# A change to a kernel

A Trainium2 kernel in raw Bass. Each change is traced through the code before it is run; then its result is given, and at the end why.

## The inputs

From the reference program:

~~~python
D_MODEL = 2048
BATCH = 1
SEQ = 256
DEPTH = 1
GLA_HEADS = 4
GLA_DK = 256
GLA_DV = 512
GLA_GATE_RANK = 16
GLA_GATE_TEMP = 16.0
GLA_CHUNK = 64
DSA_HEADS = 16
DSA_HEAD_DIM = 128
IDX_HEADS = 16
IDX_DIM = 64
DSA_TOPK = 256
DSA_QBLOCK = 128
MEM_LEN = 256
XATTN_HEADS = 4
XATTN_HEAD_DIM = D_MODEL // XATTN_HEADS
PEER_HEADS = 8
PEER_NKEYS = 128
PEER_NEXPERTS = PEER_NKEYS * PEER_NKEYS
PEER_KEY_DIM = 256
PEER_HALF = PEER_KEY_DIM // 2
PEER_TOPK = 16
PEER_BLOCK = 64
ROPE_THETA = 10000.0
RMS_EPS = 1e-6
IN_WIDTHS = (
    GLA_HEADS * GLA_DK,
    GLA_HEADS * GLA_DK,
    GLA_HEADS * GLA_DV,
    GLA_HEADS * GLA_DV,
    GLA_GATE_RANK,
    DSA_HEADS * DSA_HEAD_DIM,
    DSA_HEAD_DIM,
    DSA_HEAD_DIM,
    IDX_HEADS * IDX_DIM,
    IDX_DIM,
    IDX_HEADS,
    D_MODEL,
    D_MODEL,
)
IN_DIM = sum(IN_WIDTHS)
kernel_name = "hybrid_gla_dsa_peer_block"
_drawn_inputs = setup_inputs
def setup_inputs(seed: int = 0) -> dict:
    key = jax.random.key(seed)
    ks = jax.random.split(key, 24)
    f32 = jnp.float32
    D = D_MODEL
    L = DEPTH
    def nrm(k, shape, scale):
        return jax.random.normal(k, shape, f32) * scale
    def gain(k, shape):
        return 1.0 + 0.02 * jax.random.normal(k, shape, f32)
    return {
        "x": nrm(ks[0], (BATCH, SEQ, D), 1.0),
        "mem": nrm(ks[1], (BATCH, MEM_LEN, D), 1.0),
        "positions": jnp.broadcast_to(jnp.arange(SEQ, dtype=jnp.int32), (BATCH, SEQ)),
        "norm_mix_g": gain(ks[2], (L, D)),
        "w_in": nrm(ks[3], (L, D, IN_DIM), D ** -0.5),
        "gla_gate_w2": nrm(ks[4], (L, GLA_GATE_RANK, GLA_HEADS * GLA_DK), GLA_GATE_RANK ** -0.5),
        "gla_gate_b": nrm(ks[5], (L, GLA_HEADS * GLA_DK), 0.1),
        "gla_head_norm_g": gain(ks[6], (L, GLA_HEADS, GLA_DV)),
        "w_proj_gla": nrm(ks[7], (L, GLA_HEADS * GLA_DV, D), (GLA_HEADS * GLA_DV) ** -0.5),
        "w_proj_dsa": nrm(ks[8], (L, DSA_HEADS * DSA_HEAD_DIM, D), (DSA_HEADS * DSA_HEAD_DIM) ** -0.5),
        "w_out": nrm(ks[9], (L, D, D), D ** -0.5),
        "norm_x_g": gain(ks[10], (L, D)),
        "norm_mem_g": gain(ks[11], (L, D)),
        "w_xq": nrm(ks[12], (L, D, XATTN_HEADS * XATTN_HEAD_DIM), D ** -0.5),
        "w_xk": nrm(ks[13], (L, D, XATTN_HEADS * XATTN_HEAD_DIM), D ** -0.5),
        "w_xv": nrm(ks[14], (L, D, XATTN_HEADS * XATTN_HEAD_DIM), D ** -0.5),
        "w_xo": nrm(ks[15], (L, XATTN_HEADS * XATTN_HEAD_DIM, D), (XATTN_HEADS * XATTN_HEAD_DIM) ** -0.5),
        "norm_ffn_g": gain(ks[16], (L, D)),
        "peer_wq": nrm(ks[17], (L, D, PEER_HEADS * PEER_KEY_DIM), D ** -0.5),
        "peer_sub_keys": nrm(ks[18], (L, PEER_HEADS, 2, PEER_NKEYS, PEER_HALF), PEER_HALF ** -0.5),
        "peer_u": nrm(ks[19], (L, PEER_NEXPERTS, D), D ** -0.5),
        "peer_v": nrm(ks[20], (L, PEER_NEXPERTS, D), 0.5),
        "norm_final_g": gain(ks[21], (D,)),
    }
def setup_inputs(seed=0):
    import zlib
    import numpy as np
    out = dict(_drawn_inputs(seed))
    spreads = {}
    factors = {'gla_head_norm_g': 2.787,
     'norm_x_g': 4.819,
     'norm_mem_g': 3.886,
     'norm_final_g': 7.622,
     'norm_ffn_g': 5.867}
    for name, (base, spread) in spreads.items():
        noise = np.random.default_rng([zlib.crc32(name.encode()), seed]).standard_normal(out[name].shape)
        drawn = base * np.exp(spread * noise) if base else spread * noise
        out[name] = jnp.asarray(drawn.astype(out[name].dtype))
    for name, factor in factors.items():
        out[name] = (out[name] * factor).astype(out[name].dtype)
    return out
~~~

## The kernel

This version passes the check below. Parts that the changes do not touch are left out, as marked.

~~~python
from contextlib import ExitStack, contextmanager
import numpy as np
import concourse.bass as bass
from concourse import mybir
F32 = mybir.dt.float32
F32R = mybir.dt.float32r
I32 = mybir.dt.int32
U32 = mybir.dt.uint32
ALU = mybir.AluOpType
ACT = mybir.ActivationFunctionType
AX = mybir.AxisListType
P = 128
T = 256
TT = T // P
D = 2048
# ... lines 16 to 25 left out
PEER_H, NKEYS, PTOP = 8, 128, 16
GROUPS = TT * PEER_H
RING = 8
BATCH = 4
VCOLS = D // 2
LATE = (GROUPS - 2, GROUPS - 1)
EARLY = LATE[0]
LATE_UNIT = 32
# ... lines 34 to 72 left out
def constants():
# ... lines 74 to 76 left out
    for n, m in enumerate(LEVELS):
# ... lines 78 to 88 left out
        self.eng, self.sem, self.apart, self.base, self.n = eng, sem, apart, 0, 0
# ... lines 90 to 115 left out
def hybrid_block(nc, a):
    ctx = ExitStack()
    sems = {}
    def sem(name):
        if name not in sems:
            sems[name] = ctx.enter_context(nc.semaphore(name))
        return sems[name]
    base = (nc.sbuf_base + 63) // 64 * 64
    K = 1024
    def sb(name, shape, at, dt=F32):
        return nc.alloc_sbuf_tensor_at("b_" + name, [P] + list(shape), dt, offset=base + int(at))[:]
    RAW, HI, LO, ACTV, ATTN, HT, SCR, MRG, WRK, SML = (0, 32 * K, 48 * K, 64 * K, 96 * K, 128 * K, 144 * K, 160 * K,
# ... lines 128 to 134 left out
    att_lo = sb("att_lo", [KT, T], ATTN + 16 * K, F32R)
    hT = sb("hT", [KT, T], HT)
    scr = sb("scr", [KT, T], SCR)
    merged = sb("merged", [KT, T], MRG)
    xN = sb("xN", [TT, D], MRG)
    kcT = sb("kcT", [KT, T], MRG)
    vcN = sb("vcN", [TT, D], WRK)
    memN = sb("memN", [TT, D], SCR)
    memT = sb("memT", [KT, T], WRK)
    SMALLW = 3 * P + IDX_H + RANK
    ROWS = DH + IDX_H + RANK
    small_w = sb("small_w", [KT, SMALLW], ATTN)
    cos_d, sin_d, cos_i, sin_i = (sb(n, [T], WRK + k * K) for k, n in enumerate(("cos_d", "sin_d", "cos_i", "sin_i")))
    kiT = sb("kiT", [T], WRK + 4 * K)
    kdT = sb("kdT", [T], WRK + 5 * K)
    vdN = sb("vdN", [TT, DH], WRK + 6 * K)
    score = sb("score", [3 * P], WRK + 7 * K)
    sel_work = sb("sel_work", [3 * P], WRK + 8.5 * K)
    keep = sb("keep", [3 * P], WRK + 10 * K)
    relu = sb("relu", [2, 3 * P], WRK + 11.5 * K)
    idx_w = sb("idx_w", [TT, IDX_H], WRK + 14.5 * K)
    top8 = sb("top8", [8], WRK + 14.75 * K)
    pos_i = sb("pos_i", [T], WRK + 7 * K, I32)
    pos_f = sb("pos_f", [T], WRK + 8 * K)
    angle = sb("angle", [T], WRK + 9 * K)
    turns = sb("turns", [T], WRK + 10 * K)
    qbuf = sb("qbuf", [2, 2, T], SCR)
    swap = sb("swap", [2, T], SCR + 4 * K)
    rot = sb("rot", [2, T], SCR + 6 * K)
    probs = sb("probs", [4, 3, P], SCR + 8 * K)
    cum = sb("cum", [2 * GLA_H, T], WRK)
    attn = sb("attn", [3, P], WRK + 8 * K)
    decay = [sb(f"decay{n}", [2, T], WRK + (9.5 + 2 * n) * K) for n in range(2)]
    osq = sb("osq", [4, T], WRK + 9.5 * K)
    gz = sb("gz", [8, T], SCR)
    ge = sb("ge", [8, T], SCR + 8 * K)
    qg = sb("qg", [2, T], SCR)
    kg = sb("kg", [2, T], SCR + 2 * K)
    onorm = sb("onorm", [4, T], SCR)
    vg = sb("vg", [TT, DV], SCR + 4 * K)
    swish = sb("swish", [4, T], SCR + 8 * K)
    zlev = [sb("zlev0", [2, T], SCR + 12 * K), sb("zlev1", [2, T], SCR + 14 * K), sb("zlev2", [2, T], WRK + 13.5 * K)]
    qx = sb("qx", [2, 4, T], SCR)
    px = sb("px", [2, TT, T], SCR + 8 * K)
    pxT = sb("pxT", [2, TT, T], SCR + 12 * K)
    hN = sb("hN", [TT, D], WRK)
    xnN = sb("xnN", [TT, D], HT)
    skN = sb("skN", [2 * PEER_H, P], MRG)
    skT = sb("skT", [2 * PEER_H, P], MRG + 8 * K)
    qp = sb("qp", [2, 2, T], MRG)
    sims = sb("sims", [GROUPS, 2, NKEYS], SCR)
    R = MRG + 4 * K
    sc = sb("sc", [2, NKEYS], R)
    sc2 = sb("sc2", [2, NKEYS], R + K)
    cand = sb("cand", [PTOP, PTOP], R + 2 * K)
    cand2 = sb("cand2", [PTOP, PTOP], R + 3 * K)
    u_ring = sb("u_ring", [RING, D], ACTV)
    u_first = sb("u_first", [RING // 2, D], RAW)
    spread = sb("spread", [TT, NKEYS, P], RAW)
    late_row = [sb(f"late_row{n}", [D], RAW + n * 64 * K) for n in range(2)]
    late_sum = sb("late_sum", [D], RAW + 8 * K)
    row_hot = sb("row_hot", [RING, NKEYS], MRG)
    col_hot = sb("col_hot", [SPREAD, NKEYS], MRG + 8 * K)
    e_hi = sb("e_hi", [2, BATCH, T], MRG, F32R)
# ... lines 199 to 205 stand in the diff
    ones = sb("ones", [T], s1)
    gains = sb("gains", [G_ROWS], s1 + K)
    g_low = sb("g_low", [T], s1 + K + 384)
    rstd = sb("rstd", [T], s1 + 2 * K + 384)
    masked = sb("masked", [TT, P], s1 + 3 * K + 384)
    sg = sb("sg", [2, 2, T], s1 + 4 * K + 384)
    low_rows = sb("low_rows", [TT, RANK], s1 + 5 * K + 384)
    gain_rows = sb("gain_rows", [P], s1 + 4 * K + 384)
    w2 = sb("w2", [GLA_H * DK], WRK + 11.5 * K)
    isel_all = sb("isel_all", [2, GROUPS * PTOP], s1 + 4 * K + 384)
    w_all = sb("w_all", [GROUPS * PTOP], s1 + 6 * K + 384)
    turned = sb("turned", [3, T], SML + 4 * C_MASK)
    onehot = sb("onehot", [PTOP, PTOP], s1)
    idx_all = sb("idx_all", [GROUPS * PTOP], s1 + K + 384, U32)
    gates_all = sb("gates_all", [GROUPS * PTOP], s1 + 2 * K + 384)
    s0 = s1 + 3 * K + 384
    tv = sb("tv", [2, PTOP], s0)
    ti = sb("ti", [2, PTOP], s0 + 128, U32)
    tif = sb("tif", [2, PTOP], s0 + 256)
    cv = sb("cv", [PTOP], s0 + 384)
    ci = sb("ci", [PTOP], s0 + 448, U32)
    cpart = sb("cpart", [2, PTOP], s0 + 512, U32)
    cpartf = sb("cpartf", [2, PTOP], s0 + 640)
    s2 = s1 + 8 * K + 384
    negmax = sb("negmax", [8], s2)
    psums = sb("psums", [8], s2 + 32)
    prec = sb("prec", [8], s2 + 64)
    gsum = sb("gsum", [8], s2 + 96)
    stat = sb("stat", [8], s2 + 128)
    egate = sb("egate", [PTOP], s2 + 160)
    dots = sb("dots", [PTOP], s2 + 224)
    gelu = sb("gelu", [PTOP], s2 + 288)
    stage_place = sb("stage_place", [3, SPREAD], s2 + 672)
    late_dots = sb("late_dots", [4], s2 + 864)
    stage_idx = sb("stage_idx", [4, PTOP], s2 + 416, U32)
    assert base + s2 + 880 <= nc.sbuf_usable_end
    ident = consts[:, C_IDENT:C_IDENT + P]
    def const(n):
        return consts[:, n:n + 1]
    def mask(n):
        return consts[:, C_MASK + n * P:C_MASK + (n + 1) * P]
    bank = [nc.alloc_psum_tensor(f"bank{n}", [P, 512], F32)[:] for n in range(8)]
    proj = [bank[c].rearrange("p (n t) -> p n t", n=2) for c in range(2)]
    w_landed = [sem(f"w_landed{s}") for s in range(2 * UQ)]
    w_high = sem("w_high")
    w_split = sem("w_split")
    units_used = sem("units_used")
    bank_free = [sem(f"bank_free{c}") for c in range(2)]
    def unit(p, c, q=0):
        return 8 * p + 4 * c + q
    def halves(x, m):
        return x.rearrange("p a (n s m) -> p (a n) s m", s=2, m=m)
    def load_pair(sp, apart, p, sources):
        for c, (w, col) in enumerate(sources):
            rows = w.rearrange("(q k p) n -> q p k n", q=UQ, p=P)
            for q in range(UQ):
                apart(w_split, unit(p, c, q) - 2 * UQ + 1)
                sp.dma_start(raw[:, UQ * c + q], rows[q][:, :, bass.ds(col, CH)]).then_inc(w_landed[UQ * c + q], 16)
    def split_high(act, p, c):
        for q in range(UQ):
            act.wait_ge(w_landed[UQ * c + q], p * 16 + 16)
            wait(act, units_used, unit(p, c, q) - UQ + 1)
            act.activation(w_hi[:, q], raw[:, UQ * c + q], ACT.Copy).then_inc(w_high, 1)
    def split_low(dve, p, c):
        for q in range(UQ):
            dve.wait_ge(w_high, unit(p, c, q) + 1)
            dve.tensor_tensor(w_lo[:, q], raw[:, UQ * c + q], w_hi[:, q].bitcast(F32), ALU.subtract).then_inc(w_split, 1)
    def multiply(pe, p, c, hi, lo, tokens_out=False, operand=None):
        wait(pe, bank_free[c], p)
        for q in range(UQ):
            pe.wait_ge(w_split, unit(p, c, q) + 1)
            if operand is not None:
                operand_ready(pe, operand, q + 1)
            for n in range(2):
                for k in range(UK):
                    kt = UK * q + k
                    for t, (x, w) in enumerate(((hi, w_hi), (lo, w_hi), (hi, w_lo))):
# ... lines 283 to 286 left out
                        mm = pe.matmul(proj[c][:, n], lhs, rhs, start=(q == 0 and n == 0 and k == 0 and t == 0),
                                       stop=(q == UQ - 1 and k == UK - 1 and t == 2), skip_group_check=True)
# ... lines 289 to 291 left out
    def evacuating(eng, split, p, evac, last=False):
        split(eng, p, 1)
        evac(p, 0)
        if not last:
# ... lines 296 to 343 left out
    def operand_low(eng, tag, src, hi, lo, pool=False, quarters=range(4)):
        for q in quarters:
            if (q in LOW_BY_POOL[tag]) == pool:
                eng.wait_ge(sem("operand_high"), nth(OPERANDS, tag, 4) + q + 1)
                s = slice(4 * q, 4 * q + 4)
                eng.tensor_tensor(lo[:, s], src[:, s], hi[:, s].bitcast(F32), ALU.subtract
# ... lines 350 to 357 left out
        before = nth(TURNED, tag, 8)
# ... lines 359 to 366 left out
        before = nth(TURNED, tag, 8)
# ... lines 368 to 371 left out
    def row_tile(k, first=False):
# ... lines 373 to 389 left out
    def _(sp):
# ... lines 391 to 401 left out
        def stream(first, lo, hi, w, col=0):
# ... lines 403 to 415 left out
        for first, name in ((XK, "w_xk"), (WO, "w_out"), (XV, "w_xv"), (XQ, "w_xq"), (XO, "w_xo"), (PQ, "peer_wq")):
            stream(first, 0, 4, square(name))
        sp.wait_ge(sem("dotted"), PEER_H * PTOP)
        sp.wait_ge(sem("seeded"), 1)
        v_rows = a["peer_v"][0]
        def load_values(b, first=False):
            for n in range(4 * BATCH):
                if not (first and n < 4):
                    apart(sem("v_split"), b * 4 * BATCH + (n - 3))
                rows = v_rows[bass.ds(b * 2 * BATCH * P + n // 2 * P, P)]
                sp.dma_start(v_raw[n % 4], rows[:, n % 2 * VCOLS:(n % 2 + 1) * VCOLS]).then_inc(v_landed[n % 4], 16)
        load_values(0, first=True)
        with sp.Fori(1, NKEYS // (2 * BATCH)) as b:
            load_values(b)
        sp.wait_ge(sem("v_split"), 2 * NKEYS - 2)
# ... lines 431 to 438 left out
    def _(pool):
        apart = Apart(pool, sem("keep_ready"))
        def drop_hidden(out, in_, fill, done):
            pool.affine_select(out=out[:, 0:P], in_=in_[:, 0:P], compare_op=ALU.is_ge, fill=fill, base=0,
                               pattern=[[-1, P]], channel_multiplier=1)
            pool.affine_select(out=out[:, P:3 * P], in_=in_[:, P:3 * P], compare_op=ALU.is_ge, fill=fill, base=P,
                               pattern=[[-1, T]], channel_multiplier=1).then_inc(done, 1)
# ... lines 446 to 463 left out
        def gather_rows(g, slot, early=False, chunk=None):
# ... lines 465 to 469 left out
            for k in range(PTOP):
# ... lines 471 to 481 left out
                if chunk is not None and k % 4 == 3:
# ... lines 483 to 486 left out
        def mark_places(c, before, count=SPREAD, part=None):
# ... lines 488 to 494 left out
            for k in range(count) if part is None else range(4 * part, 4 * part + 4):
# ... lines 496 to 520 left out
        for n, g in enumerate(LATE):
# ... lines 522 to 526 left out
        def split_weights(b, slot):
            if b > 1:
                apart(sem("v_used"), (b - 1) * 2 * BATCH)
            w = spread[:, :, b * BATCH:(b + 1) * BATCH].rearrange("p a i t -> p i a t")
            hi, lo = (x[:, slot].rearrange("p i (a t) -> p i a t", a=TT) for x in (e_hi, e_lo))
            pool.tensor_copy(hi, w).then_inc(sem("e_high"), 1)
            apart(sem("e_high"), b)
            pool.tensor_tensor(lo, w, hi.bitcast(F32), ALU.subtract).then_inc(sem("e_split"), 1)
        pool.wait_ge(sem("spread_copied"), T // 4)
        first = LATE_UNIT // (2 * BATCH)
# ... lines 537 to 553 left out
        for b in range(first + 25, NKEYS // BATCH):
            split_weights(b, b % 2)
    @block.scalar
    def _(act):
# ... lines 558 to 574 left out
        for n, tab in enumerate((sin_d, cos_d, sin_i, cos_i)):
            act.wait_ge(sem("angles"), n + 1)
            act.activation(tab, tab, ACT.Sin).then_inc(sem("tables"), 1)
        def swap_halves(src, w, done):
# ... lines 579 to 581 left out
            ins.then_inc(done, 1)
# ... lines 583 to 597 left out
        def dsa_exp(j, par):
            for hh in range(2):
                n = 2 * par + hh
                act.wait_ge(sem("dsa_max"), j * 2 + hh + 1)
                for t, (lo, hi) in enumerate(((0, 1), (1, 3))):
# ... lines 603 to 644 left out
        def gate_step(first, gate_evac=sigmoid_gate):
# ... lines 646 to 773 left out
                    cross_copy_turned(h - 1)
            evacuating(act, split_high, XQ + h, evac)
        cross_exp(XH - 1)
        cross_high(XH - 2)
        cross_copy_turned(XH - 1)
        cross_high(XH - 1)
        run(XO, 0, 4, nothing)
        act.wait_ge(bank_free[1], PQ)
        squares(act, "h3", hT, (0, 2))
        for j in range(8):
            act.wait_ge(sem("rows_turned"), j + 1)
            act.activation(hN[:, j // 4, (j % 4) * 512:(j % 4 + 1) * 512], bank[2 + j % 4], ACT.Copy).then_inc(sem("h_rows"), 1)
        norm_root(act, "h3")
        operand_high(act, "h3", scr, att_hi)
        for n in range(4):
            act.wait_ge(sem("keys_turned"), n + 1)
            act.activation(skT[:, 4 * n:4 * n + 4], bank[2 + n].rearrange("p (g n) -> p g n", g=4), ACT.Copy
                           ).then_inc(sem("keys_ready"), 1)
        split_high(act, PQ, 1)
        operand_ready(act, "h3")
        for t in range(TT):
            act.wait_ge(sem("h_rows"), 8)
            act.activation(scr.rearrange("p k t -> p (k t)")[:, t * D:(t + 1) * D], hN[:, t], ACT.Square,
                           accum_out=gsum[:, t:t + 1]).then_inc(sem("row_squares"), 1)
        act.wait_ge(sem("row_squares"), 2)
        act.activation(stat[:, 0:2], gsum[:, 0:2], ACT.Sqrt, scale=1.0 / D, bias=const(EPSC)).then_inc(sem("row_root"), 1)
        def peer_pair(p, i, last=False):
            def evac(p, c):
                multiplied(act, p, c)
                wait(act, sem("peer_scored"), i * 2 - 2 + c + 1)
                act.activation(qp[:, c], proj[c], ACT.Copy).then_inc(bank_free[c], 1)
            if i > 0:
                split_high(act, p, 1)
            evac(p, 0)
            if not last:
                split_high(act, p + 1, 0)
            evac(p, 1)
            for c in range(2):
                act.wait_ge(sem("peer_scored"), i * 2 + c + 1)
                view = bank[2 + c].rearrange("p (s t n) -> p s t n", s=2, t=TT)
                for t in range(TT):
                    dst = sims[:, bass.ds(i * 2 + (t * PEER_H + c), 1)].rearrange("p g s n -> p (g s) n")
                    ins = act.activation(dst, view[:, :, t], ACT.Copy)
                ins.then_inc(sem("sims_ready"), 1)
        act.wait_ge(sem("keys_ready"), 4)
        def gate_exp(g):
            act.wait_ge(sem("cands_ready"), g + 1)
            act.activation(egate, cv, ACT.Exp, bias=stat[:, 4:5], accum_out=stat[:, 5:6]).then_inc(sem("gate_exped"), 1)
        def spread_out(c, t):
            for m in range(SPREAD // 4):
                act.wait_ge(sem("token_spread"), c * SPREAD + 4 * m + 4)
                act.activation(spread[:, t, :, bass.ds(c * SPREAD + (4 * m - t * P), 4)].rearrange("p i t -> p t i"),
                               bank[m % 2].rearrange("p (t i) -> p t i", t=4),
                               ACT.Copy).then_inc(sem("spread_copied"), 1)
        def turned_tables(t):
            act.wait_ge(sem("tables_in_bank"), t + 1)
            act.activation(turned[:, :, t * P:(t + 1) * P], bank[0][:, 0:3 * P].rearrange("p (n t) -> p n t", n=3), ACT.Copy
                           ).then_inc(sem("tables_turned"), 1)
        def expert_gelu(g):
            act.wait_ge(sem("dotted"), g * PTOP + PTOP)
            wait(act, sem("weights_ready"), g)
            act.activation(gelu, dots, ACT.Gelu_apprx_tanh).then_inc(sem("gelu_ready"), 1)
        def values_high(at, steps, first=False):
            for n in steps:
                act.wait_ge(v_landed[n % 4], at * 16 + (n // 4 + 1) * 16)
                if not (first and n < 2):
                    act.wait_ge(sem("v_high_used"), at * 4 + (n - 1))
                act.activation(v_hi[:, n % 2], v_raw[n % 4], ACT.Copy).then_inc(sem("v_high"), 1)
        peer_pair(PQ, 0)
        peer_pair(PQ + 1, 1)
        gate_exp(0)
        peer_pair(PQ + 2, 2)
        gate_exp(1)
        peer_pair(PQ + 3, 3, last=True)
        expert_gelu(0)
        gate_exp(2)
        gate_exp(3)
        with act.Fori(1, 8) as g:
            expert_gelu(g)
            gate_exp(g + 3)
        turned_tables(0)
        with act.Fori(8, EARLY - 1) as g:
            expert_gelu(g)
            gate_exp(g + 3)
            spread_out(g - 8, 0)
        expert_gelu(EARLY - 1)
        spread_out(EARLY - 1 - 8, 0)
        for c in range(ALONE, PEER_H):
            spread_out(c, 0)
        turned_tables(1)
        with act.Fori(8, GROUPS - 1) as c:
            spread_out(c, 1)
        values_high(0, range(2), first=True)
        spread_out(GROUPS - 1, 1)
        act.wait_ge(sem("spread_copied"), T // 4)
        act.activation(e_hi[:, 0].rearrange("p i (a t) -> p i a t", a=TT),
                       spread[:, :, 0:BATCH].rearrange("p a i t -> p i a t"), ACT.Copy).then_inc(sem("first_high"), 1)
        values_high(0, range(2, 16), first=True)
        values_high(4, range(16))
        for phase in range(4):
            with act.Fori(0, 4) as i:
                values_high(i * 3 + (LATE_UNIT // 4 + 12 * phase), range(12))
            if phase % 2 == 0:
                act.wait_ge(sem("late_dots"), 2 * phase + 4)
                act.activation(gelu, dots, ACT.Gelu_apprx_tanh).then_inc(sem("gelu_ready"), 1)
        with act.Fori(14, 16) as b:
            values_high(b * 4, range(16))
        for n in (0, 1, 4, 5, 2, 3, 6):
            act.wait_ge(sem("v_used"), 2 * NKEYS - 1 + n % 4 // 2)
            ins = act.activation(hN[:, n // 4, n % 4 * 512:(n % 4 + 1) * 512], bank[n], ACT.Square, accum_out=gsum[:, n:n + 1])
        ins.then_inc(sem("out_squares"), 1)
        act.wait_ge(sem("out_summed"), 1)
        act.activation(stat[:, 6:8], stat[:, 6:8], ACT.Sqrt, scale=1.0 / D, bias=const(EPSC)).then_inc(sem("out_root"), 1)
    @block.tensor
    def _(pe):
        pe.wait_ge(sem("consts_landed"), 16)
        for half in range(2):
            pe.wait_ge(sem(f"x_landed{half}"), 16)
            turn_in(pe, "x", xN, range(4 * half, 4 * half + 4))
        pe.wait_ge(sem("gains_landed"), 16 * 7)
        pe.transpose(bank[7][:, 0:G_ROWS], gain_rows[0:G_ROWS], ident[0:G_ROWS, 0:G_ROWS]).then_inc(sem("gains_turned"), 1)
        pe.wait_ge(sem("ones_ready"), 1)
        norm_sum(pe, "x")
        pe.wait_ge(sem("small_landed"), 16 * 6)
        pe.wait_ge(sem("copied_in"), 8)
        pe.wait_ge(sem("gains_ready"), 1)
        def small(out, lhs, rhs):
            for k in range(KT):
                normed(pe, "x", k // 4 + 1)
                mm = pe.matmul(out, lhs(k), rhs(k), start=(k == 0), stop=(k == KT - 1))
            return mm
        small(bank[2][:, 0:T], lambda k: small_w[:, k, 0:P], lambda k: scr[:, k]).then_inc(sem("small_done"), 1)
        small(bank[3][:, 0:T], lambda k: small_w[:, k, P:2 * P], lambda k: scr[:, k]).then_inc(sem("small_done"), 1)
# ... lines 907 to 941 left out
        def dsa_values(j, par):
            for hh in range(2):
# ... lines 944 to 946 left out
                pe.matmul(b[:, 0:T], vdN[:, 0], probs[:, n, 0:2], start=True, stop=False, skip_group_check=True)
                pe.matmul(b[:, P:T], vdN[:, 1], probs[:, n, 2], start=False, stop=True, skip_group_check=True
# ... lines 949 to 988 left out
        def gla_head(h):
# ... lines 990 to 1015 left out
            for e in range(4):
                b, o = bank[6 + e // 2], (e % 2) * T
                pe.matmul(b[:, o:o + T], vg[:, 0, e * P:(e + 1) * P], attn[:, 0:2], start=True, stop=False,
                          skip_group_check=True)
                mm = pe.matmul(b[:, o + P:o + T], vg[:, 1, e * P:(e + 1) * P], attn[:, 2], start=False, stop=True,
                               skip_group_check=True)
# ... lines 1022 to 1044 left out
        def run(first, lo, hi, hi_op, lo_op, tokens_out=False):
# ... lines 1046 to 1099 left out
        def turn_rows(steps):
            for j in steps:
                if j >= 4:
                    pe.wait_ge(sem("h_rows"), j - 3)
                t = j // 4
                for k in range(4):
                    mm = pe.transpose(bank[2 + j % 4][:, k * P:(k + 1) * P], hT[:, (j % 4) * 4 + k, t * P:(t + 1) * P], ident)
                mm.then_inc(sem("rows_turned"), 1)
        turn_rows(range(8))
        norm_sum(pe, "h3")
        for g in range(2 * PEER_H):
            if g % 4 == 0:
                pe.wait_ge(sem("h_rows"), 5 + g // 4)
            mm = pe.transpose(bank[2 + g // 4][:, (g % 4) * P:(g % 4 + 1) * P], skN[:, g], ident)
            if g % 4 == 3:
                mm.then_inc(sem("keys_turned"), 1)
        def peer_pair(i):
            for c in range(2):
                multiply(pe, i + PQ, c, att_hi, att_lo, operand="h3" if isinstance(i, int) else None)
            if isinstance(i, int):
                pe.wait_ge(sem("keys_ready"), 4)
            for c in range(2):
                pe.wait_ge(bank_free[c], i + PQ + 1)
                wait(pe, sem("sims_ready"), i * 2 + c - 1)
                for s in range(2):
                    for t in range(TT):
                        o = (s * TT + t) * NKEYS
                        mm = pe.matmul(bank[2 + c][:, o:o + NKEYS], qp[:, c, s, t * P:(t + 1) * P],
                                       skT[:, bass.ds(i * 4 + 2 * c + s, 1)].rearrange("p g n -> p (g n)"), start=True, stop=True)
                mm.then_inc(sem("peer_scored"), 1)
        peer_pair(0)
        with pe.Fori(1, 4) as i:
            peer_pair(i)
        def turn_tables(t):
            pe.wait_ge(sem("weights_ready"), min((t + 1) * PEER_H, EARLY))
            wait(pe, sem("spread_copied"), t * P // 4)
            for n, src in enumerate((isel_all[:, 0], isel_all[:, 1], w_all)):
                mm = pe.transpose(bank[0][:, n * P:(n + 1) * P], src[:, t * P:(t + 1) * P], ident)
            mm.then_inc(sem("tables_in_bank"), 1)
            pe.wait_ge(sem("tables_turned"), t + 1)
        def spread_weights(c, first=False, shared=False):
            for k in range(SPREAD):
                if k % 4 == 0 and not (first and k < 8):
                    pe.wait_ge(sem("spread_copied"), c * (SPREAD // 4) + (k // 4 - 1))
                if not shared:
                    pe.wait_ge(sem("places_marked"), c * SPREAD + k + 1)
                elif k < PLACES:
                    pe.wait_ge(sem("places_marked"), c * PLACES + (ALONE * (SPREAD - PLACES) + k + 1))
                elif k % 4 == 0:
                    pe.wait_ge(sem("more_places"), c * ((SPREAD - PLACES) // 4) + ((k - PLACES) // 4 + 1 - ALONE * (SPREAD - PLACES) // 4))
                if shared:
                    pe.wait_ge(sem("rows_ready"), c * SPREAD + (k + 1 - ALONE * SPREAD))
                else:
                    pe.wait_ge(sem("rows_marked"), c * SPREAD + k + 1)
                pe.matmul(bank[k // 4 % 2][:, k % 4 * P:(k % 4 + 1) * P], col_hot[:, k], row_hot[:, k % RING], start=True,
                          stop=True).then_inc(sem("token_spread"), 1)
        def seed(banks):
            for n in banks:
                mm = pe.matmul(bank[n], ident, hN[:, n // 4, n % 4 * 512:(n % 4 + 1) * 512], start=True, stop=False,
                               skip_group_check=True)
            return mm
        def values(b, first=False, last=False):
            for n in range(4 * BATCH):
                if first and n == 0:
# ... lines 1164 to 1178 stand in the diff
        turn_tables(0)
        spread_weights(0, first=True)
        with pe.Fori(1, ALONE) as c:
            spread_weights(c)
        with pe.Fori(ALONE, PEER_H) as c:
            spread_weights(c, shared=True)
        turn_tables(1)
# ... lines 1186 to 1192 stand in the diff
        pe.wait_ge(sem("late_used"), 4 * PTOP)
        for n in range(4):
            pe.matmul(bank[4 + n], ident, late_sum[:, n * 512:(n + 1) * 512], start=False, stop=False, skip_group_check=True)
        values(NKEYS // (2 * BATCH) - 1, last=True)
    @block.vector
    def _(dve):
        link = Chain(dve, sem("vector_step"), Apart(dve, sem("ones_ready")))
        dve.memset(ones, 1.0).then_inc(sem("ones_ready"), 1)
        dve.wait_ge(sem("copied_in"), 8)
        squares(dve, "x", hT, (1, 3), on_activation=False)
        sum_tiles(dve, "x")
        dve.wait_ge(sem("gains_ready"), 1)
        norm_scale(dve, link, "x", hT, G_MIX)
        operand_low(dve, "x", scr, act_hi, act_lo)
        split_low(dve, 0, 0)
        dve.wait_ge(sem("gains_landed"), 16 * 7)
        link(dve.tensor_copy(pos_f, pos_i))
        for inv, sin_t, cos_t in ((INV_D, sin_d, cos_d), (INV_I, sin_i, cos_i)):
            link(dve.tensor_scalar(angle, pos_f, const(inv), None, ALU.mult))
            for tab, shift in ((sin_t, 0.0), (cos_t, 0.25)):
                link(dve.tensor_scalar(turns, angle, 1.0 / (2 * np.pi), shift, ALU.mult, ALU.add))
                link(dve.tensor_scalar(turns, turns, ROUND, None, ALU.add))
                link(dve.tensor_scalar(turns, turns, ROUND, None, ALU.subtract))
                link(dve.scalar_tensor_tensor(out=tab, in0=turns, scalar=-TWO_PI_1, in1=angle, op0=ALU.mult, op1=ALU.add))
                link(dve.scalar_tensor_tensor(out=tab, in0=turns, scalar=-TWO_PI_2, in1=tab, op0=ALU.mult, op1=ALU.add))
                link(dve.scalar_tensor_tensor(out=tab, in0=turns, scalar=-TWO_PI_3, in1=tab, op0=ALU.mult, op1=ALU.add))
                link(dve.tensor_scalar(tab, tab, shift * 2 * np.pi, PI, ALU.add, ALU.min))
                dve.tensor_scalar(tab, tab, -PI, None, ALU.max).then_inc(sem("angles"), 1)
        dve.wait_ge(sem("tables"), 4)
        for tab, sgn in ((sin_d, SGN_D), (sin_i, SGN_I)):
            link(dve.tensor_scalar(tab, tab, const(sgn), None, ALU.mult))
        def rope(src, n, cos_t, sin_t, out, done, bank_done=None):
            wide = [P, n, T]
            ins = dve.tensor_tensor(rot[:, 0:n], src, cos_t.unsqueeze(1).broadcast_to(wide), ALU.mult)
            if bank_done is not None:
                ins.then_inc(bank_done, 1)
            link(dve.tensor_tensor(swap[:, 0:n], swap[:, 0:n], sin_t.unsqueeze(1).broadcast_to(wide), ALU.mult))
            dve.tensor_tensor(out, rot[:, 0:n], swap[:, 0:n], ALU.add).then_inc(done, 1)
        dve.wait_ge(sem("small_swapped"), 1)
        rope(bank[2][:, 0:T].unsqueeze(1), 1, cos_i, sin_i, kiT.unsqueeze(1), sem("small_roped"))
        dve.wait_ge(sem("small_swapped"), 2)
        rope(bank[3][:, 0:T].unsqueeze(1), 1, cos_d, sin_d, kdT.unsqueeze(1), sem("small_roped"))
        def index_add(s):
            if s == 0:
                dve.wait_ge(sem("small_copied"), 1)
            for h in range(4 * s, 4 * s + 4):
                dve.wait_ge(sem("idx_relued"), h + 1)
                wait(dve, sem("idx_added"), h)
                for t, (lo, hi) in enumerate(((0, P), (P, 3 * P))):
                    w = idx_w[:, t, h:h + 1]
                    if h == 0:
                        ins = dve.tensor_scalar(score[:, lo:hi], relu[:, 0, lo:hi], w, None, ALU.mult)
                    else:
                        ins = dve.scalar_tensor_tensor(out=score[:, lo:hi], in0=relu[:, h % 2, lo:hi], scalar=w,
                                                       in1=score[:, lo:hi], op0=ALU.mult, op1=ALU.add)
                ins.then_inc(sem("idx_added"), 1)
        def select():
            dve.wait_ge(sem("hidden_dropped"), 1)
            for lo, hi in ((0, P), (P, 3 * P)):
                if lo == P:
                    split_low(dve, DQ + 1, 0)
                for _ in range(TOPK // 8):
                    link(dve.max(top8, sel_work[:, lo:hi]))
                    link(dve.match_replace(sel_work[:, lo:hi], top8, sel_work[:, lo:hi], TAKEN))
            dve.tensor_scalar(score, sel_work, 2 * HIDDEN, None, ALU.is_le).then_inc(sem("selected"), 1)
        def dsa_softmax(j, par):
            if isinstance(j, int) and j == 0:
                dve.wait_ge(sem("keep_ready"), 1)
                link(dve.tensor_scalar(keep, keep, 1.0, -NEG, ALU.subtract, ALU.mult))
            for hh in range(2):
# ... lines 1263 to 1266 left out
                for t, (lo, hi) in enumerate(((0, 1), (1, 3))):
# ... lines 1268 to 1272 left out
            for hh in range(2):
# ... lines 1274 to 1276 left out
                for t, (lo, hi) in enumerate(((0, 1), (1, 3))):
# ... lines 1278 to 1280 left out
        def dsa_low(j):
            for hh in range(2):
                dve.wait_ge(sem("dsa_high"), j * 2 + hh + 1)
                o = bass.ds(j * 2 + hh, 1)
                dve.tensor_tensor(att_lo[:, o], bank[6 + hh][:, 0:T].unsqueeze(1), att_hi[:, o].bitcast(F32), ALU.subtract
# ... lines 1286 to 1333 left out
        link(dve.scalar_tensor_tensor(out=gz.rearrange(flat), in0=gz.rearrange(flat), scalar=0.0, in1=ge.rearrange(flat),
                                      op0=ALU.min, op1=ALU.subtract))
# ... lines 1336 to 1343 left out
        def gla_head(h):
            def level_diff(lev):
# ... lines 1346 to 1348 left out
                dve.tensor_tensor(decay[lev % 2].rearrange(blocks, m=2 * m), c, c[:, :, m - 1:m].broadcast_to([P, T // m, 2 * m]),
                                  ALU.subtract).then_inc(sem("gla_diff"), 1)
# ... lines 1351 to 1405 left out
            dve.tensor_tensor(att_lo[:, o], onorm, att_hi[:, o].bitcast(F32), ALU.subtract).then_inc(sem("gla_operand"), 1)
# ... lines 1407 to 1431 left out
        def run(first, lo, hi, evac=None):
# ... lines 1433 to 1461 left out
        def cross_low(h):
            dve.wait_ge(sem("cross_high"), h + 1)
            for n in range(2):
                o = slice(4 * h + 2 * n, 4 * h + 2 * n + 2)
                ins = dve.tensor_tensor(act_lo[:, o], bank[6 + n].rearrange("p (e t) -> p e t", e=2), act_hi[:, o].bitcast(F32),
                                        ALU.subtract)
# ... lines 1468 to 1488 left out
        operand_low(dve, "h3", scr, att_hi, att_lo, quarters=(2, 3))
        def norm_rows(t):
            if t == 0:
                dve.wait_ge(sem("row_root"), 1)
                link(dve.reciprocal(stat[:, 2:4], stat[:, 0:2]))
                dve.wait_ge(sem("ffn_gain_landed"), 16 * TT)
            link(dve.scalar_tensor_tensor(out=xnN[:, t], in0=hN[:, t], scalar=stat[:, 2 + t:3 + t], in1=xnN[:, t], op0=ALU.mult,
                                          op1=ALU.mult))
        def top16(*rows):
            link(*[dve.max(v[:, 0:8], src) for v, i, src, rest in rows])
            link(*[dve.max_index(i[:, 0:8], v[:, 0:8], src) for v, i, src, rest in rows],
                 *[dve.match_replace(rest, v[:, 0:8], src, TAKEN) for v, i, src, rest in rows])
            link(*[dve.max(v[:, 8:16], rest) for v, i, src, rest in rows])
            link(*[dve.max_index(i[:, 8:16], v[:, 8:16], rest) for v, i, src, rest in rows])
        wide = [P, PTOP, PTOP]
        iota = consts[:, C_IOTA:C_IOTA + PTOP].unsqueeze(1).broadcast_to(wide)
        def route(g):
            at = bass.ds(g * PTOP, PTOP)
            link(dve.tensor_copy(sc, sims[:, bass.ds(g, 1)].rearrange("p g s n -> p (g s) n")))
            top16(*[(tv[:, s], ti[:, s], sc[:, s], sc2[:, s]) for s in range(2)])
            wait(dve, sem("gate_exped"), g)
            link(dve.tensor_copy(tif, ti),
                 dve.tensor_tensor(cand, tv[:, 0].unsqueeze(2).broadcast_to(wide), tv[:, 1].unsqueeze(1).broadcast_to(wide),
                                   ALU.add))
            top16((cv, ci, cand.rearrange("p a b -> p (a b)"), cand2.rearrange("p a b -> p (a b)")))
            dve.tensor_scalar(stat[:, 4:5], cv[:, 0:1], -1.0, None, ALU.mult).then_inc(sem("cands_ready"), 1)
            link(dve.tensor_scalar(cpart[:, 0], ci, 4, None, ALU.logical_shift_right),
                 dve.tensor_scalar(cpart[:, 1], ci, PTOP - 1, None, ALU.bitwise_and))
            link(dve.tensor_copy(cpartf, cpart))
            hot = (onehot, cand2)
            link(*[dve.tensor_tensor(hot[s], cpartf[:, s].unsqueeze(2).broadcast_to(wide), iota, ALU.is_equal)
                   for s in range(2)])
            link(*[dve.tensor_tensor(hot[s], hot[s], tif[:, s].unsqueeze(1).broadcast_to(wide), ALU.mult) for s in range(2)])
            link(*[dve.tensor_reduce(isel_all[:, s, at], hot[s], AX.X, ALU.add) for s in range(2)])
            dve.scalar_tensor_tensor(out=idx_all[:, at], in0=isel_all[:, 0, at], scalar=float(NKEYS), in1=isel_all[:, 1, at],
                                     op0=ALU.mult, op1=ALU.add).then_inc(sem("routed"), 1)
            dve.wait_ge(sem("gate_exped"), g + 1)
            link(dve.reciprocal(stat[:, 5:6], stat[:, 5:6]))
            link(dve.tensor_scalar(gates_all[:, at], egate, stat[:, 5:6], None, ALU.mult))
        def dot_rows(g, t):
            for k in range(PTOP):
                dve.wait_ge(u_landed[k % RING], g * 32 + (k // RING + 1) * 16)
                u = row_tile(k, first=isinstance(g, int) and g == 0)
                dve.tensor_tensor_reduce(u, u, xnN[:, t], 1.0, 0.0, ALU.mult, ALU.add, dots[:, k:k + 1]
                                         ).then_inc(sem("dotted"), 1)
        def weigh(g):
            at = bass.ds(g * PTOP, PTOP)
            dve.wait_ge(sem("gelu_ready"), g + 1)
            dve.tensor_tensor(w_all[:, at], gelu, gates_all[:, at], ALU.mult).then_inc(sem("weights_ready"), 1)
        def mark_rows(c):
            if isinstance(c, int):
                dve.wait_ge(sem("tables_turned"), c // PEER_H + 1)
            for k in range(SPREAD):
                if k == PLACES:
                    dve.wait_ge(sem("token_spread"), c * SPREAD)
                    for j in range(PLACES, SPREAD, 4):
                        dve.tensor_tensor(col_hot[:, j:j + 4], consts[:, C_IOTA:].unsqueeze(1).broadcast_to([P, 4, NKEYS]),
                                          turned[:, 1, bass.ds(c * SPREAD + j, 4)].unsqueeze(2).broadcast_to([P, 4, NKEYS]),
                                          ALU.is_equal).then_inc(sem("more_places"), 1)
                dve.wait_ge(sem("token_spread"), c * SPREAD + (k + 1 - RING))
                token = bass.ds(c * SPREAD + k, 1)
                dve.tensor_scalar(row_hot[:, k % RING], consts[:, C_IOTA:], turned[:, 0, token], turned[:, 2, token],
                                  ALU.is_equal, ALU.mult).then_inc(sem("rows_ready"), 1)
# ... lines 1552 to 1560 stand in the diff
                for k in range(4):
                    at = i * 3 + (LATE_UNIT // 4 + 12 * phase)
                    values_low(at, (3 * k,))
                    dve.wait_ge(sem(f"late_landed{k % 2}"), i * 32 + (phase * 128 + k // 2 * 16 + 16))
                    row = late_row[k % 2]
                    if phase % 2 == 0:
                        dve.tensor_tensor_reduce(row, row, xnN[:, 1], 1.0, 0.0, ALU.mult, ALU.add, late_dots[:, k:k + 1]
                                                 ).then_inc(sem("late_used"), 1)
                    else:
                        dve.wait_ge(sem("late_used"), i * 4 + (phase * PTOP + k))
                        dve.scalar_tensor_tensor(out=late_sum, in0=row, scalar=w_all[:, bass.ds(i * 4 + (g * PTOP + k), 1)],
                                                 in1=late_sum, op0=ALU.mult, op1=ALU.add).then_inc(sem("late_used"), 1)
                    values_low(at, (3 * k + 1, 3 * k + 2))
                    if phase % 2 == 0 and k == 3:
                        dve.wait_ge(sem("late_used"), i * 4 + (phase * PTOP + 4))
                        dve.tensor_copy(dots[:, bass.ds(i * 4, 4)], late_dots).then_inc(sem("late_dots"), 1)
                        dve.wait_ge(sem("late_dots"), i + (2 * phase + 1))
        run(PQ, 0, 1, nothing)
        norm_rows(0)
        run(PQ, 1, 2, nothing)
        dve.wait_ge(sem("sims_ready"), 1)
        route(0)
        split_low(dve, PQ + 2, 1)
        norm_rows(1)
        split_low(dve, PQ + 3, 0)
        dve.wait_ge(sem("sims_ready"), 2)
        route(1)
        evacuating(dve, split_low, PQ + 3, nothing, last=True)
        dot_rows(0, 0)
        link(dve.memset(w_all[:, EARLY * PTOP:], 0.0))
        dve.wait_ge(sem("sims_ready"), PEER_H)
        route(2)
        weigh(0)
        route(3)
        with link.loop(1, 8, ROUTE_PER) as g:
            dot_rows(g, 0)
            route(g + 3)
            weigh(g)
        with link.loop(8, EARLY - 1, ROUTE_PER) as g:
            dot_rows(g, 1)
            route(g + 3)
            weigh(g)
        dot_rows(EARLY - 1, 1)
        weigh(EARLY - 1)
        for c in range(ALONE, PEER_H + 1):
            mark_rows(c)
        with dve.Fori(9, GROUPS) as c:
            mark_rows(c)
        values_low(0, range(2), first=True)
        dve.wait_ge(sem("first_high"), 1)
        hi, lo = (x[:, 0].rearrange("p i (a t) -> p i a t", a=TT) for x in (e_hi, e_lo))
        dve.tensor_tensor(lo, spread[:, :, 0:BATCH].rearrange("p a i t -> p i a t"), hi.bitcast(F32), ALU.subtract
                          ).then_inc(sem("first_split"), 1)
        values_low(0, range(2, 16), first=True)
        values_low(4, range(16))
        for n, g in enumerate(LATE):
            late_rows(g, 2 * n)
            if n == 0:
                dve.wait_ge(sem("e_split"), 7)
                link(dve.memset(late_sum, 0.0))
            weigh(g)
            dve.wait_ge(sem("weights_ready"), g + 1)
            late_rows(g, 2 * n + 1)
        with dve.Fori(14, 16) as b:
            values_low(b * 4, range(16))
        dve.wait_ge(sem("v_used"), 2 * NKEYS)
# ... lines 1627 to 1657 left out
~~~

## The check

Each version is built for the chip and then run in the instruction-level simulator with its race detector on. The run must end, and the outputs must be finite and agree with the reference within bounds. A version can fail by a data race, a semaphore race, a deadlock, NaN or inf, wrong values, a read of memory that it has not written, or a refusal by the build. The simulator fills memory that was never written with NaN and refuses most reads of bytes that still belong to an earlier tile.

## Change 1, to the kernel above

~~~diff
--- before.py
+++ after.py
@@ -199,7 +199,7 @@
     e_lo = sb("e_lo", [2, BATCH, T], MRG + 8 * K, F32R)
     v_raw = [sb(f"v_raw{n}", [VCOLS], (HT if n < 2 else WRK + 4 * K) + n % 2 * 4 * K + n // 2 * 4 * K) for n in range(4)]
     v_hi = sb("v_hi", [2, VCOLS], SCR, F32R)
-    v_lo = sb("v_lo", [2, VCOLS], SCR + 8 * K, F32R)
+    v_lo = [sb(f"v_lo{n}", [VCOLS], at, F32R) for n, at in enumerate((SCR + 8 * K, SCR + 12 * K, WRK, WRK + 4 * K))]
     gfin = sb("gfin", [D], HT)
     consts = sb("consts", [C_END], SML)
     s1 = SML + 4 * ((C_END + 7) // 8 * 8)
@@ -1164,15 +1164,17 @@
                     pe.wait_ge(sem("first_split"), 1)
                 elif n % (2 * BATCH) == 0:
                     pe.wait_ge(sem("e_split"), b * 2 + n // (2 * BATCH))
-                pe.wait_ge(sem("v_split"), b * 4 * BATCH + n + 1)
+                pe.wait_ge(sem("v_high"), b * 4 * BATCH + n + 1)
                 slot, i, v = n // (2 * BATCH), n // 2 % BATCH, n % 2
-                for parts, x, done in (((e_hi, e_lo), v_hi, "v_high_used"), ((e_hi,), v_lo, "v_used")):
+                for parts, x, done in (((e_hi, e_lo), v_hi[:, v], "v_high_used"), ((e_hi,), v_lo[n % 4], "v_used")):
+                    if done == "v_used":
+                        pe.wait_ge(sem("v_split"), b * 4 * BATCH + n + 1)
                     for t in range(TT):
                         for e in parts:
                             for m in range(2):
                                 mm = pe.matmul(bank[4 * t + 2 * v + m], e[:, slot, i, t * P:(t + 1) * P],
-                                               x[:, v, m * 512:(m + 1) * 512], start=False,
-                                               stop=(last and n >= 4 * BATCH - 2 and x is v_lo), skip_group_check=True)
+                                               x[:, m * 512:(m + 1) * 512], start=False,
+                                               stop=(last and n >= 4 * BATCH - 2 and done == "v_used"), skip_group_check=True)
                     mm.then_inc(sem(done), 1)
         pe.wait_ge(sem("sims_ready"), PEER_H)
         seed(range(2, 8)).then_inc(sem("seeded"), 1)
@@ -1186,7 +1188,7 @@
         with pe.Fori(8, GROUPS) as c:
             spread_weights(c, shared=True)
         pe.wait_ge(sem("spread_copied"), T // 4)
-        seed(range(2))
+        seed(range(2)).then_inc(sem("seeded"), 1)
         values(0, first=True)
         with pe.Fori(1, NKEYS // (2 * BATCH) - 1) as b:
             values(b)
@@ -1552,9 +1554,11 @@
         def values_low(at, steps, first=False):
             for n in steps:
                 dve.wait_ge(sem("v_high"), at * 4 + n + 1)
-                if not (first and n < 2):
-                    dve.wait_ge(sem("v_used"), at * 4 + (n - 1))
-                dve.tensor_tensor(v_lo[:, n % 2], v_raw[n % 4], v_hi[:, n % 2].bitcast(F32), ALU.subtract
+                if first and n == 2:
+                    dve.wait_ge(sem("seeded"), 2)
+                if not (first and n < 4):
+                    dve.wait_ge(sem("v_used"), at * 4 + (n - 3))
+                dve.tensor_tensor(v_lo[n % 4], v_raw[n % 4], v_hi[:, n % 2].bitcast(F32), ALU.subtract
                                   ).then_inc(sem("v_split"), 1)
         def late_rows(g, phase):
             with dve.Fori(0, 4) as i:
~~~

### Trace

1. The hunks in order.
 - Hunk 1: `v_lo` changes from one `[2, VCOLS]` tensor at SCR + 8K to four `[VCOLS]` tensors at SCR + 8K, SCR + 12K, WRK and WRK + 4K, in F32R.
 - Hunk 2: in `values`, PE waits on `v_high` before the high products and on `v_split` only before the low products. The operands become `v_hi[:, v]` and `v_lo[n % 4]`, and the stop test uses `done`.
 - Hunk 3: `seed(range(2))` now increments `seeded`.
 - Hunk 4: `values_low` gains a wait on `seeded` >= 2 at n = 2. Its `v_used` wait loosens from n - 1 to n - 3, and it writes `v_lo[n % 4]`.

2. Hunk 1, addresses. VCOLS = 1024, so each buffer is 4 KiB. `v_lo[0]` and `v_lo[1]` keep the bytes of the old pair. `v_lo[2]` takes WRK..WRK+4K and `v_lo[3]` takes WRK+4K..WRK+8K. `v_raw[2]` is at WRK + 4K + 0 + 4K = WRK + 8K and `v_raw[3]` is at WRK + 12K, so neither overlaps. `v_hi` ends at SCR + 8K. `hN` covers WRK..WRK+16K, so the two new buffers lie on `hN[:, 0]`.

3. Can `v_lo[2]` or `v_lo[3]` overwrite `hN` before PE has used it as a seed? Banks 2 and 3 read `hN[:, 0, 1024:2048]`, which is WRK+4K..8K, and banks 0 and 1 read WRK..WRK+4K. Both sets increment `seeded`, to 1 and then 2, from one engine whose matmuls complete in program order (the Trainium skill's TensorE page). `dve.wait_ge(sem("seeded"), 2)` stands before step 2, the first write to `v_lo[2]`, and step 3 follows it on the same queue. SP's `seeded` >= 1 can still be met only by the first increment. The new wait closes this overlap.

4. Does the wait on `seeded` deadlock? PE reaches `seed(range(2))` after `spread_copied` reaches T // 4 and before `values(0, first=True)`. DVE has by then issued all `mark_rows`, and splits 0 and 1 do not wait for the seed. `first_split` is also incremented before split 2. No cycle appears.

5. At the tail, the final Square writes `hN`, which now lies on `v_lo`. For n = 0, 1 it writes WRK..WRK+4K after `v_used` >= 255. That covers step 254, the last user of `v_lo[2]`. For n = 2, 3 it writes WRK+4K..8K after `v_used` >= 256, which covers step 255 and `v_lo[3]`. Both match the slots exactly.

6. Reuse of `v_lo`: step s writes slot s % 4 after `v_used` >= s - 3, so steps 0..s-4 are done.
 - Step 4 waits for 1.
 - Step 16 (at = 4, n = 0) waits for 13.
 - The late steps have absolute number at * 4 + n, and since at * 4 is a multiple of 4, the slot n % 4 is right.
 - Step 255 (at = 60, n = 15) waits for 252, and step 251 is the previous user of slot 3.
 On the read side, PE waits for `v_split` >= s + 1 before the low products. These accesses are ordered.

7. Reuse of `v_raw`: SP reloads for step s after `v_split` >= s - 3, so split s - 4 is done. That split itself waited for `v_high` of its step, so ACT's read is also finished. The change leaves this intact.

8. Operands and stop flags: `v_hi[:, v]` and `v_lo[n % 4]` are `[P, 1024]`, and `x[:, m * 512:(m + 1) * 512]` has 512 columns, one bank. F32R matches the other operands. `done == "v_used"` selects the same matmuls as `x is v_lo` did. Slot v equals n % 2, so `v_hi` keeps its parity.

9. Reuse of `v_hi`, which still has two slots. ACT writes `v_hi[:, n % 2]` at step s after `act.wait_ge(sem("v_high_used"), at * 4 + (n - 1))`, which is s - 1, so PE has finished the high products of step s - 2. The slot has a second reader: `dve.tensor_tensor(v_lo[n % 4], v_raw[n % 4], v_hi[:, n % 2].bitcast(F32), ALU.subtract`. Does anything make ACT wait for split s - 2? Before the change, PE waited for `v_split` >= s - 1 before the high products of step s - 2, so `v_high_used` implied the split. That wait now comes after the high products.

10. Steps 2 and 3 first. ACT at step 2 needs `v_high_used` >= 1. PE step 0 needs `first_split`, which DVE issues after splits 0 and 1, and the Trainium skill states that VectorE's queue is strict FIFO. So both early splits precede those overwrites, and the first reuse is covered.

11. Step 4 overwrites `v_hi[:, 0]`, which split 2 reads.
 - ACT's first wait is `v_landed[0]` >= 32. SP issued that load after `v_split` >= 1, which covers split 0 only.
 - ACT's second wait is `v_high_used` >= 3. PE increments it after the high products of step 2, for which it waited on `v_high` >= 3.
 - Earlier in PE's order, the low products of step 1 waited for `v_split` >= 2, so splits 0 and 1 are done. Split 2 is step index 2 and brings `v_split` to 3, which nobody on this path has waited for.
 - DVE's split 2 waits for `v_high` >= 3 and `seeded` >= 2; these order it after ACT's step 2 but not before ACT's step 4.
 So the read of `v_hi[:, 0]` by DVE and the write by ACT are unordered.

12. Do other semaphores supply the edge for general s? The path from PE's high products of s - 2 contains only the low products of s - 3, hence `v_split` >= s - 2, which stops at split s - 3. The load edge stops at split s - 4. `e_split` at n % 8 == 0 comes from Pool's work on weights, and Pool's `v_used` wait lies further back. ACT's `late_dots` waits come once after each even late phase, not at every step. No edge appears.

13. A middle trip shows that the overlap is reachable in time. In `late_rows`, DVE does `values_low(at, (3 * k,))`, then waits for `late_landed` and reduces a 2048-wide row, and only afterwards runs splits 3k + 1 and 3k + 2. While DVE is in that wait, PE can run the high products of step 3k + 1 on `v_high` alone and increment `v_high_used`. ACT can then fill the slot for step 3k + 3, whose raw row needs only split 3k - 1. The delayed split 3k + 1 would then subtract the high part of the wrong row.

14. The four low buffers, the seed and the tail are all ordered. The fault is that moving PE's `v_split` wait removed the only edge from DVE's read of `v_hi` to ACT's rewrite two steps later, first exposed at step 4 against split 2. The missing edge holds on every schedule, so a data race on `v_hi` should be reported before any value is compared. Wrong values would be only a consequence of it.

Verdict before the run: it fails with a data race (chance of passing: 4 in 100).

### Result

The version failed with a data race.

~~~text
RaceCondition: Single-core race (core 0)
WRITE(b_v_hi_128) without proper synchronization with prior op READ(b_v_hi_128) which is DVE instruction #2243, but this WRITE is only synchronized with DVE instructions through #2242.
Prior Instruction I-18667 : DVE TensorTensor wait:S[seeded]>=2 out=[dt.float32r@b_v_lo2_131_set:[[1024, 128], [1, 1024]]] in=[dt.float32@b_v_raw2_126_set:[[1024, 128], [1, 1024]], dt.float32@b_v_hi_128_set:[[2048, 128], [1, 1024]]] op=AluOpType.subtract  update:S[v_split]++1
Current Instruction I-5705 : ACT Activation wait:S[v_high_used]>=3 out=[dt.float32r@b_v_hi_128_set:[[2048, 128], [1, 1024]]] in=[dt.float32@b_v_raw0_124_set:[[1024, 128], [1, 1024]], 0, 1, 0] func=ActivationFunctionType.Copy  update:S[v_high]++1
~~~

## Trying a fix

Step 11 found this fault: DVE #2243 (I-18667, `seeded` >= 2) is split 2, and ACT I-5705 (`v_high_used` >= 3) is step 4. ACT needs split s - 2 finished, so `v_split` >= s - 1; waiting in `values_high` leaves PE's early high products intact.

~~~diff
--- before.py
+++ after.py
@@ -839,4 +839,5 @@
                 if not (first and n < 2):
                     act.wait_ge(sem("v_high_used"), at * 4 + (n - 1))
+                    act.wait_ge(sem("v_split"), at * 4 + (n - 1))
                 act.activation(v_hi[:, n % 2], v_raw[n % 4], ACT.Copy).then_inc(sem("v_high"), 1)
         peer_pair(PQ, 0)
~~~

At step 4 the new wait asks for `v_split` >= 3, which counts split 2; at step s it counts split s - 2, the last DVE reader of that slot. The original chain through PE already implied this edge, so no deadlock is expected: split s - 2 needs only earlier ACT steps. Step 2 asks for 1, which does not depend on the seed. The remaining risk is a second race on the new `v_lo` bytes, where left-out lines could matter. Chance of passing: 91 in 100.

The patched version passed the check.

The pass confirms that the race is gone and shows no second one behind it; the patched version was not run on a chip. The added wait cures the fault and keeps PE's early high products and the four low buffers. It gives up only ACT's freedom to refill `v_hi` ahead of split s - 2. "split s - 2 needs only earlier ACT steps" is false: split 2 also waits for `seeded` >= 2, and later splits for `v_used`.

## Why change 1 failed

A buffer with two readers needs an edge from each to its refill. Before the change, PE's `v_split` wait stood ahead of the high products, so `v_high_used` also vouched for DVE's read. The Trainium skill's overview has engines ordered only through semaphores and calls unsynced access to the same memory a real hazard, so a chip can be harmed: a late split would subtract another row's high part (not run).

The trace in hindsight. The forecast was right. Steps 9 and 11 decided it, and both hold: step 9 found the second reader that lost its edge, step 11 the pair that the message names.

The failing result reports only the first race. The patched version's pass settles, for the simulator, the doubts over `hN`, the four low buffers and the `seeded` wait, whose lines it keeps. Step 13's delayed split was not run.

To carry over. When a wait is moved later on one engine, list every buffer whose refill relied on it through that engine's next increment, and check each other reader of that buffer against the refill.
